# A change to a kernel

A Trainium2 kernel in raw Bass. Each change is traced through the code before it is run; then its result is given, and at the end why.

## The inputs

From the reference program:

~~~python
D_MODEL = 1024
BATCH = 1
SEQ = 1024
DEPTH = 1
DEC_BATCH = 8
DEC_SEQ = 8
PAST_LEN = 2048
PAGE_SIZE = 128
N_HEADS = 8
HEAD_DIM = 64
ATT_WIDTH = N_HEADS * HEAD_DIM
IDX_HEADS = 8
IDX_DIM = 64
TOPK_MAX = 256
Q_BLOCK = 128
HG_HEADS = 4
HG_DK = 128
HG_DV = 128
HG_QK_WIDTH = HG_HEADS * HG_DK
HG_WIDTH = HG_HEADS * HG_DV
HG_CHUNK = 64
PLE_DIM = 256
RMS_EPS = 1e-6
IN_SPLITS = (ATT_WIDTH, ATT_WIDTH, ATT_WIDTH, ATT_WIDTH, IDX_HEADS * IDX_DIM, IDX_DIM, IDX_HEADS, HG_QK_WIDTH, HG_QK_WIDTH, HG_WIDTH, HG_WIDTH, D_MODEL, D_MODEL)
N_IN = sum(IN_SPLITS)
kernel_name = "hybrid_dsa_hgrn2_gated_merge_step"
_drawn_inputs = setup_inputs
def setup_inputs(seed: int = 0) -> dict:
    key = jax.random.key(seed)
    ks = jax.random.split(key, 24)
    n_pages = PAST_LEN // PAGE_SIZE
    n_used = DEC_BATCH * n_pages
    n_phys = n_used + n_used // 4
    def nrm(k, shape, scale):
        return jax.random.normal(k, shape, jnp.float32) * scale
    perm = jax.random.permutation(ks[0], n_phys)
    page_table = perm[:n_used].reshape(DEC_BATCH, n_pages).astype(jnp.int32)
    lb_noise = nrm(ks[1], (DEPTH + 1, HG_QK_WIDTH), 0.3)
    hgrn_lb_logits = lb_noise.at[DEPTH].add(1.0)
    return {
        "x_prompt": nrm(ks[2], (BATCH, SEQ, D_MODEL), 1.0),
        "x_sample": nrm(ks[3], (DEC_BATCH, DEC_SEQ, D_MODEL), 1.0),
        "p_prompt": nrm(ks[4], (DEPTH, BATCH, SEQ, PLE_DIM), 1.0),
        "p_sample": nrm(ks[5], (DEPTH, DEC_BATCH, DEC_SEQ, PLE_DIM), 1.0),
        "cache_k": nrm(ks[6], (DEPTH, n_phys, PAGE_SIZE, N_HEADS, HEAD_DIM), 1.0),
        "cache_v": nrm(ks[7], (DEPTH, n_phys, PAGE_SIZE, N_HEADS, HEAD_DIM), 1.0),
        "cache_kidx": nrm(ks[8], (DEPTH, n_phys, PAGE_SIZE, IDX_DIM), 1.0),
        "state_hgrn": nrm(ks[9], (DEPTH, DEC_BATCH, HG_HEADS, HG_DK, HG_DV), 0.5),
        "page_table": page_table,
        "g_pre": 1.0 + nrm(ks[10], (DEPTH, D_MODEL), 0.05),
        "g_post": 1.0 + nrm(ks[11], (DEPTH, D_MODEL), 0.05),
        "w_in": nrm(ks[12], (DEPTH, D_MODEL, N_IN), D_MODEL ** -0.5),
        "hgrn_lb_logits": hgrn_lb_logits,
        "hgrn_norm_g": 1.0 + nrm(ks[13], (DEPTH, HG_DV), 0.05),
        "w_branch_a": nrm(ks[14], (DEPTH, ATT_WIDTH, D_MODEL), ATT_WIDTH ** -0.5),
        "w_branch_b": nrm(ks[15], (DEPTH, HG_WIDTH, D_MODEL), HG_WIDTH ** -0.5),
        "w_out": nrm(ks[16], (DEPTH, D_MODEL, D_MODEL), D_MODEL ** -0.5),
        "w_ple_gate": nrm(ks[17], (DEPTH, D_MODEL, D_MODEL), D_MODEL ** -0.5),
        "w_ple_proj": nrm(ks[18], (DEPTH, PLE_DIM, D_MODEL), PLE_DIM ** -0.5),
    }
def setup_inputs(seed=0):
    import zlib
    import numpy as np
    out = dict(_drawn_inputs(seed))
    spreads = {}
    factors = {}
    for name, (base, spread) in spreads.items():
        noise = np.random.default_rng([zlib.crc32(name.encode()), seed]).standard_normal(out[name].shape)
        drawn = base * np.exp(spread * noise) if base else spread * noise
        out[name] = jnp.asarray(drawn.astype(out[name].dtype))
    for name, factor in factors.items():
        out[name] = (out[name] * factor).astype(out[name].dtype)
    return out
~~~

## The kernel

This version passes the check below. Parts that the changes do not touch are left out, as marked.

~~~python
import concourse.bass as bass
from concourse import mybir
from contextlib import ExitStack
fp32 = mybir.dt.float32
bf16 = mybir.dt.bfloat16
f32r = mybir.dt.float32r
i32 = mybir.dt.int32
u8 = mybir.dt.uint8
ALU = mybir.AluOpType
ACT = mybir.ActivationFunctionType
AX = mybir.AxisListType
P = 128
D = 1024
KD = D // P
SEQ, BS, TS = 1024, 8, 8
NS = BS * TS
NPR = BS // 2
NT = SEQ + NS
QT = SEQ // P
TILES = QT + 1
H, HD = 8, 64
AW = H * HD
# ... lines 23 to 25 left out
HH = 4
PAST, PAGE = 2048, 128
NPG = PAST // PAGE
SK = PAST + NS
# ... lines 30 to 33 left out
WC = 256
NW = 2
TC = 384
LEVELS = 7
# ... lines 38 to 42 left out
def hybrid_layer(nc, x_p, x_s, p_p, p_s, ck, cv, cki, st, pt, g_pre, g_post, w_in, lbl, hg_g, w_a, w_b, w_o,
                 w_pg, w_pp, y_p, y_s, k_p, v_p, ki_p, s_p, k_s, v_s, ki_s, s_s):
    with ExitStack() as ctx:
# ... lines 46 to 60 left out
        ident = take(128)
# ... lines 62 to 69 left out
        b_of = take(8)
# ... lines 71 to 97 left out
        Z = top[0]
        moff = [P * i * (i + 1) // 2 for i in range(QT + 1)]
        def at(start):
            place = [start]
            def here(words):
                a = place[0]
                place[0] += words
                return place_at(a, words)
            return here
        NXB = 6
# ... lines 108 to 114 left out
        ZM = Z + 5 * NT
# ... lines 116 to 118 left out
        ZS = Z + 5 * NT + moff[QT] // 2 + SK // 2
        NREL, NKC, NPI = 3, 3, 4
# ... lines 121 to 171 left out
        KT = xq(HP * NT).rearrange("p (k t) -> p k t", k=HP)
        VN = xq(TILES * AW).rearrange("p (i n) -> p i n", i=TILES)
# ... lines 174 to 188 left out
        NKP, NEARLY = 8, 6
        kpage = [xk(AW) for _ in range(2)] + [xv(AW) for _ in range(4)] + near[:NKP - NEARLY]
# ... lines 191 to 194 left out
        C = HH * P
        def four(a):
            return a.rearrange("p (h t) -> p h t", h=HH)
        dec, hv = KT, VN
        xg = at(HN)
        hq = xg(HH * NT).rearrange("p (k t) -> p k t", k=HH)
        hk = xg(HH * NT).rearrange("p (k t) -> p k t", k=HH)
        xd = at(Y)
        oT = xd(HH * NT).rearrange("p (k t) -> p k t", k=HH)
# ... lines 204 to 206 left out
        S = [four(xd(C)) for _ in range(2)]
        KdS = four(xd(C))
        Am = xd(QT * C + HH * NS)
        Ap = Am[:, 0:QT * C].rearrange("p (i h t) -> p i h t", i=QT, h=HH)
        As = Am[:, QT * C:].rearrange("p (h t) -> p h t", h=HH)
        G = [dec] + [None] * LEVELS
        for l in list(range(3, LEVELS + 1)) + [1, 2]:
            n = (NT if l <= 3 else SEQ) >> l
            G[l] = xd(HH * n).rearrange("p (h n) -> p h n", h=HH)
        xh = at(ZM)
# ... lines 217 to 222 stand in the diff
        att_lo, att_hi = rounded("att_lo", Z, HP, NT), rounded("att_hi", Y + HH * NT, HP, NT)
        o_lo, o_hi = rounded("o_lo", Y, HH, NT), rounded("o_hi", HN + 4 * NT, HH, NT)
        NGL = 3
        xn = at(ZS + HP * NT + TILES * AW)
        gl = [xn(NT) for _ in range(NGL)]
        mixT = at(ZS)(KD * NT).rearrange("p (k t) -> p k t", k=KD)
        mt = at(Z + HP * NT)(NT)
# ... lines 230 to 232 left out
        UN = [xo(D) for _ in range(4)] + [xo2(D) for _ in range(4)] + [xp(D)]
# ... lines 234 to 355 left out
        def job_filled(q):
            if job_ends(q):
                return sem("unit_used"), slots[idx_jobs[q][0]][2] + 1
            return sem("slot_full"), sum(not job_ends(q_) for q_ in range(q + 1))
        def bank(b, n=1):
            return PS[:, 512 * b:512 * (b + n)]
# ... lines 362 to 368 left out
        groups = [(2 * g, 2 * g + 2) for g in range(QT // 2)] + [(QT, TILES)]
        def groups_at(l):
            return [g for g in range(len(groups)) if g < QT // 2 or l < 3]
        pair_no, q_no, k_no = {}, {}, {}
        for l in [-1] + list(range(LEVELS)):
            for g in groups_at(l):
                for i in range(*groups[g]):
                    pair_no[l, i] = len(pair_no)
        for l in range(LEVELS + 1):
            for g in groups_at(l - 1):
                q_no[l, g] = len(q_no)
# ... lines 380 to 385 stand in the diff
        def side(view, g, l, right):
            t0, t1 = tokens(g)
            half = 1 << l
            v = view[:, :, t0:t1].rearrange("p h (n b) -> p h n b", b=2 * half)
            return v[:, :, :, half:] if right else v[:, :, :, 0:half]
        def decay(g, l, right):
            t0, t1 = tokens(g)
            half = 1 << l
# ... lines 394 to 398 left out
        NX, NXT = len(smp_x), 4 * NPR
# ... lines 400 to 517 left out
        def sem(name):
            if name not in made:
                made[name] = ctx.enter_context(nc.semaphore(name))
            return made[name]
# ... lines 522 to 526 left out
        def filled(n):
# ... lines 528 to 530 left out
            return sem("slot_full"), N_PART + sum(unit_end[slots[m_][2]] != m_ for m_ in range(seg["idx"][1], n + 1))
# ... lines 532 to 535 left out
            def run(ins, s_, wait=True):
                count[s_.name] = count.get(s_.name, 0) + 1
                ins.then_inc(s_, 1)
                if wait:
                    eng.wait_ge(s_, count[s_.name])
# ... lines 541 to 573 left out
        def page_load(eng, dst, cache, b, g, s_):
            r = eng.value_load(pt_sb[0:1, b * NPG + g:b * NPG + g + 1], min_val=0, max_val=cache.shape[1] - 1)
            eng.dma_start(dst, cache[0][bass.ds(r, 1), :, :, :].rearrange("a p h d -> p (a h d)")).then_inc(s_, 16)
        def idx_load(eng, x, own, name):
            if x >= NXT:
                return
            c, p = smp_x[x]
            if x >= NPI:
                eng.wait_ge(sem("ring_full"), idx_ring["T", x - NPI] + 1)
            elif x >= 2:
                eng.wait_ge(sem("ring_full"), RB)
            for page in own:
                g, e = page // 2, page % 2
                col = (2 * p + e) * NPG + 4 * c + g
                r = eng.value_load(pt_sb[0:1, col:col + 1], min_val=0, max_val=cki.shape[1] - 1)
# ... lines 589 to 594 stand in the diff
            return freed(n) if j == 2 else (sem("chunk_free"), 2 * (n - over[0]) + j + 1)
        block = ctx.enter_context(nc.Block())
# ... lines 597 to 599 left out
        def _(sp):
# ... lines 601 to 632 left out
                  .then_inc(sem("small_load"), 16)
            sp.dma_start(pt_sb[0:1, :], pt.rearrange("(a b) g -> a (b g)", a=1)).then_inc(sem("small_load"), 16)
# ... lines 635 to 641 stand in the diff
            store(ki_s[0].rearrange("b t d -> (b t) d"), kiN[0:NS, QT, 0:64])
# ... lines 643 to 651 stand in the diff
                    n = x[0]
                    sp.wait_ge(*freed(n))
# ... lines 654 to 657 left out
            for g, (n, kind) in enumerate(kept_rows):
                if g < NOVER:
                    continue
                _k, _l, u, half, blk = slots[n]
# ... lines 662 to 670 left out
            units_to(SPLIT)
            for b in range(NGB):
# ... lines 673 to 679 stand in the diff
            sp.wait_ge(sem("unit_used"), SPLIT)
            for kind, b, x in smp_plan:
                if kind == "K":
                    n = b * NPG + x
                    if n < NEARLY:
# ... lines 685 to 691 stand in the diff
                        store(v_p[0, 0].rearrange("(i p) h d -> p i (h d)", p=P), VN[:, 0:QT, :])
                        store(v_s[0].rearrange("b t h d -> (b t) (h d)"), VN[0:NS, QT, :])
                if (kind, x) == ("S", 0) and b >= BS - HH:
                    h = b - (BS - HH)
                    sp.dma_start(hk[:, h, :], gates_d[slab["hk"] + h]).then_inc(sem("hg_rows"), 16)
                    sp.dma_start(hq[:, h, :], gates_d[slab["hq"] + h]).then_inc(sem("hg_rows"), 16)
            sp.wait_ge(sem("ring2_full"), ring_no["S", BS - 1, n_pch - 1] + 1)
# ... lines 699 to 701 left out
            sp.wait_ge(sem("ring2_full"), len(ring_no))
# ... lines 703 to 709 stand in the diff
                for g in range(ngl, min(m, len(back))):
# ... lines 711 to 716 left out
            sp.wait_ge(sem("hg_q"), len(q_no))
            sp.wait_ge(sem("hg_keys"), len(k_no))
            units_to(SPLIT + NW)
# ... lines 720 to 728 stand in the diff
            sp.wait_ge(sem("hg_state"), QT)
# ... lines 730 to 763 left out
            for b in range(2):
                sp.wait_ge(sem(f"state_stored{b}"), 16 * (BS // 2))
            sp.wait_ge(sem("stored"), 16 * stores)
        @block.gpsimd
        def _(pool):
# ... lines 769 to 856 left out
            for g, (n, kind) in enumerate(kept_rows):
# ... lines 858 to 860 left out
                if kind in SILU:
                    pool.wait_ge(*freed(n))
                    run(nc.gpsimd.tensor_tensor(gb[g % NGB], gb[g % NGB], zt[n_silu % 2], ALU.mult), sem("gate_silu"))
                    n_silu += 1
            split_to(SPLIT)
            for l in range(LEVELS):
                half, blk = 1 << l, 2 << l
# ... lines 868 to 882 left out
            for n in range(BS * NPG):
                if n >= NVP:
                    pool.wait_ge(sem("vpage_used"), n - NVP + 1)
                page_load(pool, vpage[n % NVP], cv, n // NPG, n % NPG, sem(f"vpage_load{n % NVP // 2}"))
            pool.wait_ge(sem("hg_decay_rows"), 16 * HH)
            for l in range(LEVELS):
                if l >= 1:
                    pool.wait_ge(sem("hg_decay"), l)
                for g in groups_at(l):
                    pool.wait_ge(sem("hg_pairs"), pair_no[l, groups[g][1] - 1] + 1)
                    kl = side(hk, g, l, False)
                    run(nc.gpsimd.tensor_tensor(kl, kl, decay(g, l, True), ALU.mult), sem("hg_keys"))
            for k in range(HP):
                pool.wait_ge(sem(f"gate_load{k % NGL}"), 16 * (k // NGL + 1))
                run(nc.gpsimd.tensor_tensor(attT[:, k, :], attT[:, k, :], gl[k % NGL], ALU.mult), sem("att_gated"))
# ... lines 898 to 900 left out
                                            ALU.subtract), sem("att_split"))
# ... lines 902 to 908 stand in the diff
            for k in range(2):
# ... lines 910 to 924 left out
        def _(pe):
            mm = nc.tensor.matmul
            tr = nc.tensor.transpose
            pe.wait_ge(sem("first_consts"), 1)
            def do_slot(n):
                kind, layout, u, half, blk = slots[n]
# ... lines 931 to 966 left out
            def idx_job(q):
                n, j = idx_jobs[q]
                _k, _l, u, half, _b = slots[n]
# ... lines 970 to 1001 left out
            def dense_part(n, j, a, b):
                kind, layout, u, half, blk = slots[n]
# ... lines 1004 to 1021 left out
            def first_turns(r):
# ... lines 1023 to 1028 left out
                elif r == 2:
                    pe.wait_ge(sem("wis_ready"), 2)
                    o = ring()
                    tr(o[0:H, 0:NS], wis[0:NS, QT, :], ident[0:NS, 0:NS]).then_inc(sem("ring_full"), 1)
                else:
                    pe.wait_ge(sem("ring_free"), 3)
                    o = ring()
                    mm(o[0:NS, 0:NS], rep_h[0:H, :], wT[0:H, :], start=True, stop=True).then_inc(sem("ring_full"), 1)
            for kind, x, part in mixed:
# ... lines 1038 to 1041 left out
                elif kind == "I":
# ... lines 1043 to 1047 left out
                    w, t = min(512, P * (i + 1) - c), P * (i - FIRST_SEL)
                    mm(o[:, 0:w], qi2[:, h, t:t + P], ki_hi[:, 0, c:c + w], start=True, stop=False)
# ... lines 1050 to 1056 stand in the diff
                        last = tr(o[:, P * g:P * g + P], pgi[x % NPI][:, g, :, :].rearrange("p e d -> p (e d)"), ident)
                    last.then_inc(sem("ring_full"), 1)
                elif kind == "S":
# ... lines 1060 to 1069 left out
                    mm(o[:, 0:w], q_hi, k_lo, start=False, stop=True).then_inc(sem("ring_full"), 1)
                elif kind == "W":
# ... lines 1072 to 1080 left out
                    mm(o, w_hi_, r_lo, start=False, stop=p == NPR - 1).then_inc(sem("idx_weighed"), 1)
# ... lines 1082 to 1122 left out
            for e in plan:
# ... lines 1124 to 1133 left out
                elif kind == "A":
# ... lines 1135 to 1138 left out
                    for j in range(i + 1):
                        for h in range(2):
                            last = mm(o[64 * h:64 * h + 64, 0:P], VN[:, j, HD * (2 * k + h):HD * (2 * k + h) + HD],
                                      PTp[h][:, j, :], start=j == 0, stop=j == i, skip_group_check=True)
# ... lines 1143 to 1149 stand in the diff
                    last.then_inc(sem("ring2_full"), 1)
                elif kind == "S":
# ... lines 1152 to 1155 left out
                    if b == 0 and x == 0:
                        pe.wait_ge(sem("queries_spread"), 1)
# ... lines 1158 to 1173 left out
                elif kind == "V":
# ... lines 1175 to 1177 left out
                    for j in range(4 * x, min(4 * x + 4, NPB)):
# ... lines 1179 to 1181 left out
                        for k in range(HP):
                            r = P if j < NPG else NS
                            v_ = vpage[n % NVP] if j < NPG else VN[0:NS, QT, :]
                            last = mm(bank(7)[32 * k:32 * k + 32, 0:P], PTs[x % PTC][0:r, j - 4 * x, 32 * k:32 * k + 32],
                                      v_[0:r, P * k:P * k + P], start=j == 0, stop=j == NPG, skip_group_check=True)
                        last.then_inc(sem("vpage_used") if j < NPG else sem("smp_pv"), 1)
                elif kind == "O":
                    pe.wait_ge(sem("smp_outm"), b + 1)
                    mm(ring2(e)[:, 0:HP * TS], outm, row_of, start=True, stop=True).then_inc(sem("ring2_full"), 1)
# ... lines 1191 to 1201 stand in the diff
                    if half >= 32:
                        for s0 in range(0, P, 2 * half):
                            s1, s2 = s0 + half, s0 + 2 * half
                            last = mm(o[s0:s1, h, s1:s2], hk[:, h, P * i + s0:P * i + s1], hq[:, h, P * i + s1:P * i + s2],
                                      start=True, stop=True, skip_group_check=True)
                    else:
                        last = mm(o[0:r, h, 0:r], hk[:, h, t], hq[:, h, t], start=True, stop=True)
                last.then_inc(sem("hg_pairs"), 1)
# ... lines 1210 to 1217 left out
            for l in [-1] + list(range(LEVELS)):
                for g in groups_at(l):
                    if l >= 0:
                        pe.wait_ge(sem("hg_q"), q_no[l, g] + 1)
                    if l >= 1:
                        pe.wait_ge(sem("hg_keys"), k_no[l, g] + 1)
                    for i in range(*groups[g]):
                        pairs(l, i)
                    if l in (0, 1):
                        if (l, g) == (0, 0):
                            pe.wait_ge(sem("hg_value_rows"), 16 * HH)
                        turned = l * len(groups) + g
                        if turned < TILES:
                            turn_values(turned)
            def turn_keys(n, i):
                r, t = rows_of(i), slice(P * i, P * i + rows_of(i))
                if n >= 3:
                    pe.wait_ge(sem("hg_kd_kept"), n)
# ... lines 1236 to 1238 left out
                last.then_inc(sem("hg_kd_turned"), 1)
            def update(i):
                pe.wait_ge(sem("hg_kd_kept"), i + 2)
                if i >= 2:
                    pe.wait_ge(sem("hg_state"), i - 1)
                u_ = four(bank(5 + i % 2))
# ... lines 1245 to 1247 left out
            def chunk_out(i):
                t = slice(P * i, P * i + P)
# ... lines 1250 to 1252 left out
                o = four(bank(3 + i % 2))
                for h in range(HH):
# ... lines 1255 to 1294 stand in the diff
            n0 = seg["merge"][0]
            def square_sum(h):
                pe.wait_ge(sem("hn_squares"), h + 1)
                o = slot_ps(n0 + h)
                for j, (t0, tn) in enumerate(T_CHUNKS):
                    last = mm(o[:, 512 * j:512 * j + tn], ones, sg[h % 2][:, t0:t0 + tn], start=True, stop=True)
# ... lines 1301 to 1401 left out
        def _(act):
# ... lines 1403 to 1406 left out
            def hn_high(i):
# ... lines 1408 to 1410 left out
                run(A(hn_hi[:, :, t], o[:, :, 0:r], ACT.Copy), sem("hn_high"))
# ... lines 1412 to 1416 left out
            def job_high(q):
# ... lines 1418 to 1420 left out
                if slots[n][0] == "ki":
# ... lines 1422 to 1424 left out
                    run(A(kiT[64:128, t], o[0:64, 0:tn], ACT.Copy), sem("ki_kept"))
# ... lines 1426 to 1428 left out
                for e, (hi, _lo, p_) in enumerate(qi_pieces(q)):
                    run(A(hi, p_, ACT.Copy), sem("qi_high") if e else ch)
# ... lines 1431 to 1445 left out
            def keep(n):
                kind, layout, u, half, blk = slots[n]
# ... lines 1448 to 1470 left out
            run(A(new_hi, kiT[:, SEQ:NT], ACT.Copy), sem("ki_kept"))
            act.wait_ge(sem("small_load"), 16 * 4)
# ... lines 1473 to 1482 stand in the diff
                    act.wait_ge(*chunk_full(n, j))
                    if g >= NGB and j == 0:
                        act.wait_ge(sem(f"gate_stored{g % NGB}"), 16 * (g // NGB))
                    run(A(gb[g % NGB][:, t0:t0 + tn], bank(j)[:, 0:tn], ACT.Copy if slots[n][0] == "hv" else ACT.Sigmoid),
                        chunk_free(n, j)[0])
                elif kind == "R":
# ... lines 1489 to 1492 left out
                    elif x == 1:
                        run(A(kiN[:, 6:QT, :], o[:, 0:2 * KIW].rearrange("p (i n) -> p i n", i=2), ACT.Copy), ch)
                        run(A(kiN[0:NS, QT, :], o[0:NS, 2 * KIW:3 * KIW], ACT.Copy), sem("ring_free"))
                    elif x == 2:
                        run(A(wT[0:H, :], o[0:H, 0:NS], ACT.Copy), sem("ring_free"))
                    else:
                        run(A(Wm[0:NS, :], o[0:NS, 0:NS], ACT.Copy), sem("ring_free"))
# ... lines 1500 to 1505 left out
                    run(A(rel[x % NREL][:, 0:w], o[:, 0:w], ACT.Relu, scale=HD ** -0.5), sem("ring_free"))
# ... lines 1507 to 1513 stand in the diff
                    if x < NREL:
# ... lines 1515 to 1519 left out
                elif kind == "C":
                    c, w = chunks_s[x]
                    act.wait_ge(sem("idx_weighed"), NPR * (x + 1))
                    run(A(isc_s[0:NS, c:c + w], bank(6 + x % 2)[0:NS, 0:w], ACT.Copy), sem("idx_sample_kept"))
# ... lines 1524 to 1526 left out
            for g, (n, kind) in enumerate(kept_rows):
# ... lines 1528 to 1537 left out
                elif kind == "hk":
                    run(A(d0, p0, ACT.Sigmoid, scale=-1.0), ch)
                    run(A(d1, p1, ACT.Sigmoid, scale=-1.0), ch)
                    run(A(gb[g % NGB], gb[g % NGB], ACT.Copy, scale=omlb[:, h:h + 1]), sem("hk_ready"))
# ... lines 1542 to 1563 left out
            for i in range(TILES):
                r = rows_of(i)
                act.wait_ge(sem("k_turned"), i + 1)
                run(A(KN[0:r, i, :], bank(6 + i % 2)[0:r, :], ACT.Copy), sem("k_kept"))
# ... lines 1568 to 1571 left out
            for e in plan:
# ... lines 1573 to 1583 left out
                elif e in ring_no and keeper(e) == "act":
                    ring_copy(act, run, lambda o, i: A(o, i, ACT.Copy), e)
            for i in range(TILES):
# ... lines 1587 to 1592 stand in the diff
                if 2 <= i < QT:
                    act.wait_ge(sem("hg_update"), i - 1)
                dst = KdN[i % 2] if i < QT else KdS
                run(A(dst[0:r, :, :], four(kd_bank(n))[0:r, :, :], ACT.Copy), sem("hg_kd_kept"))
            keep_keys(0, QT)
            keep_keys(1, 0)
# ... lines 1599 to 1611 stand in the diff
                act.wait_ge(sem("hn_sum"), h + 1)
                if h >= 2:
# ... lines 1614 to 1618 left out
            for h in range(HH):
                if h >= 2:
                    act.wait_ge(sem("hn_sum"), h - 1)
                run(A(sg[h % 2], oT[:, h, :], ACT.Square), sem("hn_squares"))
# ... lines 1623 to 1625 left out
            for h in range(HH):
                act.wait_ge(sem("gated"), h + 1)
                run(A(o_hi[:, h, :], oT[:, h, :], ACT.Copy), sem("o_high"))
            for blk in range(KD):
                act.wait_ge(sem("merged"), KD + blk + 1)
                run(A(mix_hi[blk // 4][:, blk % 4, :], mixT[:, blk, :], ACT.Copy), sem("mix_high"))
# ... lines 1632 to 1637 left out
            def h_high(i):
                act.wait_ge(sem("h_turned"), i + 1)
                o = bank(2 * (i % 2), 2).rearrange("p (k t) -> p k t", k=KD)
                for j in range(2):
                    run(A(tile(mix_hi[j], i), o[:, 4 * j:4 * j + 4, 0:rows_of(i)], ACT.Copy), sem("h_high"))
            for b in range(2):
                act.wait_ge(sem(f"state_stored{b}"), 16 * (BS // 2))
            for c in range(4):
                for i in range(TILES):
                    n, r = TILES * c + i, rows_of(i)
                    act.wait_ge(*filled_out(n, UO, sem("u_full")))
                    u_ = UN[i][0:r, WC * c:WC * c + WC]
                    run(A(u_, bank(4 + n % 4)[0:r, 0:WC], ACT.Copy), sem("u_kept"))
                    run(A(gjunk[0:r, :], u_, ACT.Square, scale=D ** -0.5, accum_out=gss[0:r, 4 * i + c:4 * i + c + 1]),
                        ch if c < 3 else sem("u_squares"))
                    if c == 0:
                        act.wait_ge(sem("p_turned"), i + 1)
                        o = bank(i % 2).rearrange("p (k t) -> p k t", k=4)
                        run(A(tile(pT_hi, i), o[:, 0:2, 0:r], ACT.Copy), sem("p_high"))
# ... lines 1657 to 1668 left out
        def _(dve):
# ... lines 1670 to 1678 left out
            def norm_rows(i):
                r, x_ = rows_of(i), xt[i % NXB][0:rows_of(i), :]
                dve.wait_ge(sem("x_root"), i + 1)
                run(V.reciprocal(rs[0:r, TILES + i:TILES + i + 1], rs[0:r, i:i + 1]), ch)
                run(V.scalar_tensor_tensor(out=x_, in0=x_, scalar=rs[0:r, TILES + i:TILES + i + 1], in1=gpre[0:r, :],
                                           op0=ALU.mult, op1=ALU.mult), sem("x_normed"))
# ... lines 1685 to 1694 left out
            for kind, x in early:
# ... lines 1696 to 1704 left out
                if (kind, x) == ("J", 8):
                    dve.wait_ge(*job_kept(6))
                    run(V.tensor_copy(ki_hi[:, 0, :], kiT[:, 0:SEQ]), sem("ki_split"))
# ... lines 1708 to 1712 left out
            run(V.tensor_scalar(omlb, lb, -1.0, 1.0, ALU.mult, ALU.add), sem("omlb_ready"))
            dve.wait_ge(sem("consts_done"), 1)
            dve.wait_ge(sem("ring_free"), 2)
            run(V.tensor_scalar(wis[:, 0:QT, :], kiN[:, 0:QT, 64:KIW], H ** -0.5, None, ALU.mult), sem("wis_ready"))
            run(V.tensor_scalar(wis[0:NS, QT, :], kiN[0:NS, QT, 64:KIW], H ** -0.5, None, ALU.mult), sem("wis_ready"))
# ... lines 1718 to 1745 left out
            for kind, x, part in mixed:
                if kind == "B":
                    spread()
                elif kind == "I":
# ... lines 1750 to 1756 left out
                    else:
                        run(V.scalar_tensor_tensor(out=dst, in0=src, scalar=wis[:, i, h:h + 1], in1=dst, op0=ALU.mult,
                                                   op1=ALU.add), sem("idx_summed"))
# ... lines 1760 to 1792 left out
            def bias(j):
# ... lines 1794 to 1804 left out
                run(V.tensor_scalar(dst, eq, -1.0, BIG, ALU.add, ALU.mult), sem("topk_bias"))
# ... lines 1806 to 1813 left out
            for h in range(H):
                p0 = 64 * (h % 2)
                src = qT[p0:p0 + 64, h // 2, SEQ:NT].rearrange("p (b q) -> p b q", b=BS)
                run(V.tensor_copy(Qz[p0:p0 + 64, h // 2, :, h % 2, :], src), ch if h < H - 1 else sem("queries_spread"))
            dve.wait_ge(sem("causal_bias"), 1)
            dve.wait_ge(sem("unit_used"), SPLIT)
            for e in plan:
                kind, b, x = e
                if kind == "R":
# ... lines 1823 to 1827 left out
                    run(V.tensor_tensor_reduce(out=p_[:, 0:nk], in0=bank(2 * (b % 2), 2)[:, 0:nk],
                                               in1=mb_p[:, moff[i]:moff[i + 1]], scale=-1.0, scalar=HUGE,
                                               op0=ALU.add, op1=ALU.min, accum_out=nm[:, b % 4:b % 4 + 1]), sem("att_max"))
                elif kind == "N":
# ... lines 1832 to 1835 left out
                    run(V.tensor_scalar(p_, p_, rinv[:, q:q + 1], None, ALU.mult), sem("att_normed"))
                elif (kind, x) == ("X", 0):
                    run(V.tensor_reduce(snm, smx[:, 0:5], AX.X, ALU.min), sem("smp_max"))
                elif kind == "M":
# ... lines 1840 to 1843 left out
                    run(V.scalar_tensor_tensor(out=outm, in0=bank(7)[:, 0:P], scalar=sri, in1=head_of, op0=ALU.mult,
                                               op1=ALU.mult), sem("smp_outm"))
                elif e in ring_no and keeper(e) == "dve":
                    ring_copy(dve, run, V.tensor_copy, e)
            def decays(l):
                n = G[l + 1].shape[2]
                two = G[l][:, :, 0:2 * n].rearrange("p h (n two) -> p h n two", two=2)
                run(V.tensor_tensor(G[l + 1], two[:, :, :, 0], two[:, :, :, 1], ALU.mult), sem("hg_decay"))
# ... lines 1852 to 1856 left out
            def scale(l, g):
                if l == 0:
                    t = slice(*tokens(g))
                    run(V.tensor_tensor(hq[:, :, t], hq[:, :, t], dec[:, :, t], ALU.mult), sem("hg_q"))
                else:
                    q = side(hq, g, l - 1, True)
                    run(V.tensor_tensor(q, q, decay(g, l - 1, False), ALU.mult), sem("hg_q"))
            def collect(l, i):
                r = rows_of(i)
                n = pair_no[l, i]
                dve.wait_ge(sem("hg_pairs"), n + 1)
                o = four(bank(n % 3))[0:r, :, 0:r]
                a_ = Ap[:, i, :, :] if i < QT else As[0:NS, :, :]
                if l < 0:
                    run(V.tensor_tensor(a_, o, ident[0:r, 0:r].unsqueeze(1).broadcast_to([r, HH, r]), ALU.mult),
# ... lines 1872 to 1887 stand in the diff
            dve.wait_ge(sem("hv_kept"), TILES)
# ... lines 1889 to 1899 stand in the diff
                u_ = four(bank(5 + i % 2))
                for h in range(HH):
# ... lines 1902 to 1918 stand in the diff
                                           op1=ALU.mult), ch)
                g = gate_no["norm", h]
                dve.wait_ge(sem(f"gate_load{g % NGL}"), 16 * (g // NGL + 1))
                run(V.tensor_tensor(oT[:, h, :], oT[:, h, :], gl[g % NGL], ALU.mult), sem("gated"))
                run(V.memset(stat[0:1, 1:2], 0.0), sem("gate_used"))
            def mix(m):
                n, g = seg["merge"][0] + m, gate_no["mix", m]
                kind, _l, _u, half, blk = slots[n]
# ... lines 1927 to 1929 left out
                for j, (p_, d_) in enumerate(t_parts(n, mixT[:, blk, :] if kind == "ya" else mt)):
                    run(V.tensor_tensor(d_, p_, g_parts[j][1], ALU.mult), free_sem["dve", n % 2] if j else ch)
# ... lines 1932 to 1947 left out
            def h_low(i):
                dve.wait_ge(sem("h_high"), 2 * i + 2)
                o = bank(2 * (i % 2), 2).rearrange("p (k t) -> p k t", k=KD)
                for j in range(2):
                    half = slice(4 * j, 4 * j + 4)
                    run(V.tensor_tensor(tile(mix_lo, i)[:, half], o[:, half, 0:rows_of(i)],
                                        tile(mix_hi[j], i).bitcast(fp32), ALU.subtract), ch if j == 0 else sem("h_split"))
            for b in range(2):
                dve.wait_ge(sem(f"state_stored{b}"), 16 * (BS // 2))
# ... lines 1957 to 1962 left out
            for i in range(TILES):
                r = rows_of(i)
                dve.wait_ge(sem("u_squares"), i + 1)
                run(V.tensor_reduce(gsum[0:r, i:i + 1], gss[0:r, 4 * i:4 * i + 4], AX.X, ALU.add), sem("out_mean"))
# ... lines 1967 to 1973 left out
                run(V.tensor_tensor(h, h, xr[i % 2][0:r, :], ALU.add), sem("h_ready"))
            h_low(TILES - 3)
            for c in range(4):
                for i in range(TILES):
# ... lines 1978 to 1981 left out
                    run(V.tensor_tensor(y, y, s_, ALU.add), sem("out_y"))
# ... lines 1983 to 2005 left out
~~~

## The check

Each version is built for the chip and then run in the instruction-level simulator with its race detector on. The run must end, and the outputs must be finite and agree with the reference within bounds. A version can fail by a data race, a semaphore race, a deadlock, NaN or inf, wrong values, a read of memory that it has not written, or a refusal by the build. The simulator fills memory that was never written with NaN and refuses most reads of bytes that still belong to an earlier tile.

## Change 1, to the kernel above

~~~diff
--- before.py
+++ after.py
@@ -217,6 +217,10 @@
         S0 = [four(xh(C)) for _ in range(2)]
         hvm = [xh(C) for _ in range(2)]
         S1 = [four(xh(C)) for _ in range(2)]
+        xh = at(ZS)
+        Hz = xh(HH * BS * 32).rearrange("p (h b q) -> p h b q", h=HH, b=BS)
+        o_rows = xh(2 * P)
+        BATCHES = (0, 4, 1, 5, 2, 6, 3, 7)
         xs_ = at(HN)
         sg = [xs_(NT) for _ in range(2)]
         gt = [xs_(NT) for _ in range(2)]
@@ -380,6 +384,7 @@
                 if l >= 1:
                     k_no[l, g] = len(k_no)
         NPAIR = len(pair_no)
+        n_low = sum(l < 5 for l, _i in pair_no)
         def tokens(g):
             a, b = groups[g]
             return P * a, P * (b - 1) + rows_of(b - 1)
@@ -589,6 +594,8 @@
                 eng.dma_start(pgi[x % NPI][:, g, e, :], cki[0][bass.ds(r, 1), :, :].rearrange("a p d -> p (a d)"))\
                    .then_inc(sem(f"{name}{x % NPI}"), 16)
         SP_PAGES, POOL_PAGES, ACT_PAGES = (0, 1, 2, 3), (4, 5), (6, 7)
+        def idx_pages(n):
+            return 16 * (len(SP_PAGES) + len(ACT_PAGES)) * len(range(n, NXT, NPI)) if n < NPI else 0
         def chunk_full(n, j):
             return filled(n) if j == 2 else (sem("chunk_full"), 2 * (n - over[0]) + j + 1)
         def chunk_free(n, j):
@@ -635,7 +642,7 @@
             units_to(3)
             sp.wait_ge(sem("small_load"), 16 * 4)
             for x in range(2):
-                idx_load(sp, x, SP_PAGES, "idx_pages_sp")
+                idx_load(sp, x, SP_PAGES, "key_pages")
             units_to(seg_unit["gates"] + 1)
             sp.wait_ge(sem("ring_free"), 2)
             store(ki_p[0, 0].rearrange("(i p) d -> p i d", p=P), kiN[:, 0:QT, 0:64])
@@ -643,9 +650,9 @@
             for kind, x, part in mixed:
                 if kind == "B":
                     for x_ in range(2, NPI):
-                        idx_load(sp, x_, SP_PAGES, "idx_pages_sp")
+                        idx_load(sp, x_, SP_PAGES, "key_pages")
                 elif kind == "T":
-                    idx_load(sp, x + NPI, SP_PAGES, "idx_pages_sp")
+                    idx_load(sp, x + NPI, SP_PAGES, "key_pages")
                 elif kind == "D" and (x[1], part[0]) == (0, 0):
                     units_to(slots[x[0]][2] + 3)
                 elif kind == "E" and x[1] == 2:
@@ -673,7 +680,7 @@
                 sp.wait_ge(sem(f"gate_stored{b}"), 16 * len(range(b, NK, NGB)))
             sp.wait_ge(sem("topk_bias"), NJ)
             for n in range(NEARLY):
-                page_load(sp, kpage[n], ck, 0, n, sem(f"kpage_load{n}"))
+                page_load(sp, kpage[n], ck, 0, n, sem(f"key_pages{n}"))
             sp.wait_ge(sem("k_kept"), TILES)
             store(k_p[0, 0].rearrange("(i p) h d -> p i (h d)", p=P), KN[:, 0:QT, :])
             store(k_s[0].rearrange("b t h d -> (b t) (h d)"), KN[0:NS, QT, :])
@@ -685,7 +692,7 @@
                         continue
                     if n >= NKP:
                         sp.wait_ge(sem("ring2_full"), ring_no["K", (n - NKP) // NPG, (n - NKP) % NPG] + 1)
-                    page_load(sp, kpage[n % NKP], ck, b, x, sem(f"kpage_load{n % NKP}"))
+                    page_load(sp, kpage[n % NKP], ck, b, x, sem(f"key_pages{n % NKP}"))
                     if n == NKP - 1:
                         for n_ in (seg["v"][1] - 1, seg["v"][1] - 2):
                             sp.wait_ge(*freed(n_))
@@ -703,7 +710,7 @@
             for h in range(HH):
                 sp.dma_start(hvT[:, h, :], gates_d[slab["hv"] + h]).then_inc(sem("hg_value_rows"), 16)
             for b in range(2):
-                sp.dma_start(S0[b], st[0, b].rearrange("h k v -> k h v")).then_inc(sem(f"state_load{b}"), 16)
+                sp.dma_start(S0[b], st[0, BATCHES[b]].rearrange("h k v -> k h v")).then_inc(sem(f"state_load{b}"), 16)
             ngl = 0
             def gates_to(m):
                 nonlocal ngl
@@ -720,9 +727,10 @@
             gates_to(HP)
             for b in range(BS):
                 sp.wait_ge(sem("hg_sstate"), b + 1)
-                sp.dma_start(s_s[0, b].rearrange("h k v -> k h v"), S1[b % 2]).then_inc(sem(f"state_stored{b % 2}"), 16)
+                sp.dma_start(s_s[0, BATCHES[b]].rearrange("h k v -> k h v"), S1[b % 2])\
+                  .then_inc(sem(f"state_stored{b % 2}"), 16)
                 if b + 2 < BS:
-                    sp.dma_start(S0[b % 2], st[0, b + 2].rearrange("h k v -> k h v"))\
+                    sp.dma_start(S0[b % 2], st[0, BATCHES[b + 2]].rearrange("h k v -> k h v"))\
                       .then_inc(sem(f"state_load{b % 2}"), 16)
                 if b == 5:
                     gates_to(HP + NGL)
@@ -902,7 +910,7 @@
             pool.wait_ge(sem("hg_state"), QT)
             pool.wait_ge(sem("hg_sstate"), BS)
             pool.wait_ge(sem("hg_out_kept"), QT)
-            pool.wait_ge(sem("hg_last_kept"), 1)
+            pool.wait_ge(sem("hg_last_kept"), 2)
             split_to(SPLIT + 6)
             pool.wait_ge(sem("wpp_load"), 16 * 2)
             pool.wait_ge(sem("unit_used"), SPLIT + 4)
@@ -1050,7 +1058,7 @@
                     mm(o[:, 0:w], qi2[:, h, t:t + P], ki_lo[:, 0, c:c + w], start=False, stop=True)\
                         .then_inc(sem("ring_full"), 1)
                 elif kind == "T":
-                    pe.wait_ge(sem(f"idx_pages_sp{x % NPI}"), 16 * (len(SP_PAGES) + len(ACT_PAGES)) * (x // NPI + 1))
+                    pe.wait_ge(sem(f"key_pages{x % NPI}"), 16 * (len(SP_PAGES) + len(ACT_PAGES)) * (x // NPI + 1))
                     pe.wait_ge(sem(f"idx_pages_pool{x % NPI}"), 16 * len(POOL_PAGES) * (x // NPI + 1))
                     o = ring()
                     for g in range(4):
@@ -1143,7 +1151,7 @@
                     last.then_inc(sem("ring2_full"), 1)
                 elif kind == "K":
                     n = b * NPG + x
-                    pe.wait_ge(sem(f"kpage_load{n % NKP}"), 16 * (n // NKP + 1))
+                    pe.wait_ge(sem(f"key_pages{n % NKP}"), idx_pages(n % NKP) + 16 * (n // NKP + 1))
                     o = ring2(e).rearrange("p (k t) -> p k t", k=HP)
                     for k in range(HP):
                         last = tr(o[:, k, :], kpage[n % NKP][:, P * k:P * k + P], ident)
@@ -1191,11 +1199,13 @@
             for e in latest.values():
                 pe.wait_ge(*ring_kept(e))
             pe.wait_ge(sem("hg_rows"), 16 * 2 * HH)
+            def pair_kept(n):
+                return (sem("hg_pairs_kept"), n + 1) if n < n_low else (sem("hg_high_pairs_kept"), n - n_low + 1)
             def pairs(l, i):
                 r, t = rows_of(i), slice(P * i, P * i + rows_of(i))
                 n = pair_no[l, i]
                 if n >= 3:
-                    pe.wait_ge(sem("hg_pairs_kept"), n - 2)
+                    pe.wait_ge(*pair_kept(n - 3))
                 o = four(bank(n % 3))
                 half = 1 << max(l, 0)
                 for h in range(HH):
@@ -1255,40 +1265,53 @@
                     mm(o[:, h, :], hv[:, i, P * h:P * h + P], Ap[:, i, h, :], start=True, stop=False)
                     last = mm(o[:, h, :], S[i % 2][:, h, :], hq[:, h, t], start=False, stop=True)
                 last.then_inc(sem("hg_out"), 1)
-            def sample_state(b):
-                pe.wait_ge(sem(f"state_load{b % 2}"), 16 * (b // 2 + 1))
-                o = four(bank(0))
+            def sample_pair(n):
+                for m in (n, n + 1):
+                    pe.wait_ge(sem(f"state_load{m % 2}"), 16 * (m // 2 + 1))
+                    for h in range(HH):
+                        last = mm(bank(0)[32 * h:32 * h + 32, P * (m % 2):P * (m % 2) + P], Hz[:, h, BATCHES[m], :],
+                                  S0[m % 2][:, h, :], start=False, stop=n == BS - 2, skip_group_check=True)
+                if n == BS - 2:
+                    last.then_inc(sem("hg_sout"), 1)
+                if n >= 2:
+                    pe.wait_ge(sem("hg_sstate"), n)
+                pe.wait_ge(sem("hg_values"), n + 2)
                 for h in range(HH):
-                    last = mm(o[:, h, TS * b:TS * b + TS], S0[b % 2][:, h, :],
-                              hq[:, h, SEQ + TS * b:SEQ + TS * b + TS], start=False, stop=b == BS - 1,
-                              skip_group_check=True)
-                if b == BS - 1:
-                    last.then_inc(sem("hg_sout"), 1)
-                if b >= 2:
-                    pe.wait_ge(sem("hg_sstate"), b - 1)
-                pe.wait_ge(sem("hg_values"), b + 1)
-                u_ = four(bank(2 if b % 2 else 7))
-                for h in range(HH):
-                    last = mm(u_[:, h, :], KdS[0:NS, h, :], hvm[b % 2][0:NS, P * h:P * h + P], start=True, stop=True)
-                last.then_inc(sem("hg_supdate"), 1)
+                    for e in range(2):
+                        t = slice(32 * e, 32 * e + 32)
+                        last = mm(four(bank(2 if e else 7))[:, h, :], KdS[t, h, :], hvm[e][t, P * h:P * h + P], start=True,
+                                  stop=True)
+                        if h == HH - 1:
+                            last.then_inc(sem("hg_supdate"), 1)
+            def turn_sample_out():
+                pe.wait_ge(sem("hg_last_kept"), 1)
+                for g in range(2):
+                    last = tr(bank(0)[:, P * (2 + g):P * (3 + g)], o_rows[:, P * g:P * g + P], ident)
+                last.then_inc(sem("hg_sout"), 1)
             pe.wait_ge(sem("hg_keys"), k_no[3, QT // 2] + 1)
             turn_keys(0, QT)
             pe.wait_ge(sem("hg_keys"), k_no[LEVELS, 0] + 1)
             turn_keys(1, 0)
-            pe.wait_ge(sem("hg_pairs_kept"), NPAIR)
+            pe.wait_ge(*pair_kept(n_low - 1))
+            pe.wait_ge(*pair_kept(NPAIR - 1))
             pe.wait_ge(sem("hv_kept"), TILES)
             pe.wait_ge(sem("hg_q"), len(q_no))
             pe.wait_ge(sem("hg_keys"), len(k_no))
-            for h in range(HH):
-                mm(four(bank(0))[:, h, 0:NS], hv[0:NS, QT, P * h:P * h + P], As[0:NS, h, :], start=h == 0,
-                   stop=False, skip_group_check=True)
+            pe.wait_ge(sem("queries_spread"), 2)
+            for g in range(2):
+                for h in range(HH):
+                    mm(bank(0)[32 * h:32 * h + 32, P * g:P * g + P], As[0:NS, h, 32 * g:32 * g + 32],
+                       hv[0:NS, QT, P * h:P * h + P], start=g == 0, stop=False, skip_group_check=True)
             for i in range(QT):
                 if i + 1 < QT:
                     turn_keys(i + 2, i + 1)
+                if i % 2 == 0:
+                    sample_pair(i)
                 update(i)
-                sample_state(i)
+                if i == QT - 1:
+                    turn_sample_out()
                 chunk_out(i)
-            pe.wait_ge(sem("hg_last_kept"), 1)
+            pe.wait_ge(sem("hg_last_kept"), 2)
             pe.wait_ge(sem("hg_out_kept"), QT)
             pe.wait_ge(sem("hg_state"), QT)
             pe.wait_ge(sem("hg_sstate"), BS)
@@ -1473,10 +1496,10 @@
             first_pages = [(x, (page,)) for x in range(2) for page in ACT_PAGES]
             for kind, x, part in mixed:
                 if kind == "I" and x % 4 == 3 and first_pages:
-                    idx_load(act, *first_pages.pop(0), "idx_pages_sp")
+                    idx_load(act, *first_pages.pop(0), "key_pages")
                 if kind == "B":
                     for x_ in range(2, NPI):
-                        idx_load(act, x_, ACT_PAGES, "idx_pages_sp")
+                        idx_load(act, x_, ACT_PAGES, "key_pages")
                 elif kind == "E":
                     n, j = x
                     g, (t0, tn) = n - over[0], T_CHUNKS[j]
@@ -1507,7 +1530,7 @@
                 elif kind == "T":
                     o = ring()
                     run(A(kc_hi[x % NKC], o, ACT.Copy), sem("smp_high"))
-                    idx_load(act, x + NPI, ACT_PAGES, "idx_pages_sp")
+                    idx_load(act, x + NPI, ACT_PAGES, "key_pages")
                 elif kind == "S":
                     o = ring()
                     w = chunks_s[smp_x[x][0]][1]
@@ -1587,6 +1610,21 @@
                 r = rows_of(i)
                 act.wait_ge(sem("hv_turned"), i + 1)
                 run(A(hv[0:r, i, :], bank(3 + i % 2)[0:r, :], ACT.Copy), sem("hv_kept"))
+            act.wait_ge(sem("hg_queries_zero"), 1)
+            act.wait_ge(sem("hg_q"), q_no[3, QT // 2] + 1)
+            for b in range(BS):
+                q = TS * (b % 4)
+                run(A(Hz[:, :, b, q:q + TS], hq[:, :, SEQ + TS * b:SEQ + TS * b + TS], ACT.Copy),
+                    ch if b < BS - 1 else sem("queries_spread"))
+            for l in (5, 6):
+                half = 1 << l
+                for i in range(QT):
+                    n = pair_no[l, i]
+                    act.wait_ge(sem("hg_pairs"), n + 1)
+                    for s0 in range(0, P, 2 * half):
+                        rows, cols = slice(s0, s0 + half), slice(s0 + half, s0 + 2 * half)
+                        run(A(Ap[rows, i, :, cols], four(bank(n % 3))[rows, :, cols], ACT.Copy),
+                            ch if s0 + 2 * half < P else sem("hg_high_pairs_kept"))
             def keep_keys(n, i):
                 r = rows_of(i)
                 act.wait_ge(sem("hg_kd_turned"), n + 1)
@@ -1599,13 +1637,18 @@
             for i in range(QT):
                 if i + 1 < QT:
                     keep_keys(i + 2, i + 1)
+                else:
+                    act.wait_ge(sem("hg_sout"), 1)
+                    run(A(o_rows, bank(0)[:, 0:2 * P], ACT.Copy), sem("hg_last_kept"))
+                    act.wait_ge(sem("hg_sout"), 2)
+                    turned = bank(0)[:, 2 * P:4 * P].rearrange("p (g h t) -> p g h t", g=2, h=HH)
+                    run(A(oT[:, :, SEQ:NT].rearrange("p h (g t) -> p g h t", g=2), turned, ACT.Copy),
+                        sem("hg_last_kept"))
                 act.wait_ge(sem("hg_out"), i + 1)
                 run(A(oT[:, :, P * i:P * i + P], four(bank(3 + i % 2)), ACT.Copy), sem("hg_out_kept"))
                 if 2 <= i < 2 + HP:
                     act.wait_ge(sem("att_gated"), i - 1)
                     run(A(att_hi[:, i - 2, :], attT[:, i - 2, :], ACT.Copy), sem("att_high"))
-            act.wait_ge(sem("hg_sout"), 1)
-            run(A(oT[:, :, SEQ:NT], four(bank(0))[:, :, 0:NS], ACT.Copy), sem("hg_last_kept"))
             act.wait_ge(sem("hg_state"), QT)
             act.wait_ge(sem("hg_sstate"), BS)
             def rescale(h):
@@ -1872,16 +1915,19 @@
                         sem("hg_pairs_kept"))
                     return
                 half = 1 << l
-                if 2 * half == P:
-                    run(V.tensor_copy(a_[0:half, :, half:P], o[0:half, :, half:P]), sem("hg_pairs_kept"))
-                    return
                 cols = [v.rearrange("p h (n b) -> p h n b", b=2 * half)[:, :, :, half:]
                         for v in (a_, levelm[0:r, l, :, 0:r], o)]
                 run(V.copy_predicated(*cols), sem("hg_pairs_kept"))
             for l in [-1] + list(range(LEVELS)):
+                if l == 3:
+                    dve.wait_ge(sem("hg_keys"), k_no[1, len(groups) - 1] + 1)
+                    run(V.memset(Hz, 0.0), sem("hg_queries_zero"))
                 for g in groups_at(l):
-                    for i in range(*groups[g]):
-                        collect(l, i)
+                    if l < 5:
+                        for i in range(*groups[g]):
+                            collect(l, i)
+                    else:
+                        dve.wait_ge(sem("hg_pairs"), pair_no[l, groups[g][1] - 1] + 1)
                     scale(l + 1, g)
                     if l >= 2 and g == 1:
                         decays(l)
@@ -1889,11 +1935,24 @@
             def values(b):
                 if b >= 2:
                     dve.wait_ge(sem("hg_supdate"), b - 1)
-                run(V.tensor_scalar(hvm[b % 2][0:NS, :], hv[0:NS, QT, :], b_of[0:NS, b:b + 1], None, ALU.mult),
+                t, b_ = slice(32 * (b % 2), 32 * (b % 2) + 32), BATCHES[b]
+                run(V.tensor_scalar(hvm[b % 2][t, :], hv[t, QT, :], b_of[t, b_:b_ + 1], None, ALU.mult),
                     sem("hg_values"))
             values(0)
             values(1)
+            def sample_update(b):
+                dve.wait_ge(sem("hg_supdate"), b + 1)
+                if b >= 2:
+                    dve.wait_ge(sem(f"state_stored{b % 2}"), 16 * (b // 2))
+                u_, g_ = four(bank(2 if b % 2 else 7)), SEQ // TS + BATCHES[b]
+                for h in range(HH):
+                    run(V.scalar_tensor_tensor(out=S1[b % 2][:, h, :], in0=S0[b % 2][:, h, :],
+                                               scalar=G[3][:, h, g_:g_ + 1], in1=u_[:, h, :],
+                                               op0=ALU.mult, op1=ALU.add), ch if h < HH - 1 else sem("hg_sstate"))
             for i in range(QT):
+                if i % 2 == 0:
+                    for b in (i, i + 1):
+                        sample_update(b)
                 dve.wait_ge(sem("hg_update"), i + 1)
                 if i >= 1:
                     dve.wait_ge(sem("hg_out"), i)
@@ -1902,17 +1961,9 @@
                     run(V.scalar_tensor_tensor(out=S[(i + 1) % 2][:, h, :], in0=S[i % 2][:, h, :],
                                                scalar=G[LEVELS][:, h, i:i + 1], in1=u_[:, h, :], op0=ALU.mult,
                                                op1=ALU.add), ch if h < HH - 1 else sem("hg_state"))
-                b = i
-                dve.wait_ge(sem("hg_supdate"), b + 1)
-                if b >= 2:
-                    dve.wait_ge(sem(f"state_stored{b % 2}"), 16 * (b // 2))
-                u_ = four(bank(2 if b % 2 else 7))
-                for h in range(HH):
-                    run(V.scalar_tensor_tensor(out=S1[b % 2][:, h, :], in0=S0[b % 2][:, h, :],
-                                               scalar=G[3][:, h, SEQ // TS + b:SEQ // TS + b + 1], in1=u_[:, h, :],
-                                               op0=ALU.mult, op1=ALU.add), ch if h < HH - 1 else sem("hg_sstate"))
-                if b + 2 < BS:
-                    values(b + 2)
+                if i % 2 == 0 and i + 2 < BS:
+                    values(i + 2)
+                    values(i + 3)
             def norm(h):
                 dve.wait_ge(sem("hn_rescale"), h + 1)
                 run(V.scalar_tensor_tensor(out=oT[:, h, :], in0=oT[:, h, :], scalar=hgg, in1=gt[h % 2], op0=ALU.mult,
~~~

### Trace

1. Hunks in order.
- Layout: `Hz` (1024 words) and `o_rows` (256 words) placed at `ZS`; `BATCHES` added.
- `n_low` counts the pairs with l < 5.
- `idx_pages(n)`, and the renaming of `idx_pages_sp*` and `kpage_load*` to shared `key_pages*` (SP, ACT, PE).
- SP: state loads and stores indexed by `BATCHES`.
- Pool: `hg_last_kept` wait goes from 1 to 2.
- PE: `pair_kept`, `sample_pair` (banks 0, 7, 2) before `update`, `turn_sample_out`, and new opening matmuls into bank 0.
- ACT: copies into `Hz`, pair copies for l = 5 and 6 into `Ap`, `o_rows`, turned output into `oT`.
- DVE: memset of `Hz`, no `collect` for l >= 5, half-width `values`, `sample_update` in pairs.

2. Shared `key_pages`. NXT = 4 * NPR = 16 and NPI = 4, so `idx_pages(0..3)` = 16 * 6 * 4 = 384, and 0 for n = 4..7. PE "T" waits run 96, 192, 288, 384. The "K" wait for n = 0 is 400, for n = 8 it is 416, for the last trip (n = 127, slot 7) it is 256. Could a K page feed a "T" wait? SP issues the first K page only after `sp.wait_ge(sem("topk_bias"), NJ)`, which follows the index scores and so the T turns. The counts close.

3. `Hz` at `ZS`. `gl` starts at `ZS + HP * NT + TILES * AW`, which suggests that `KT` (alias `dec`) begins at `ZS`; the start of `xq` is left out. If so, `Hz` covers part of `dec`. The last Pool read of `dec` is the level-0 key product, numbered `k_no[1, g]`. DVE waits for `k_no[1, len(groups) - 1] + 1` before the memset at l = 3, and its own `scale(0)` and `scale(1)` are past. The body of `decay` is left out, but the wait fits a per-level `G[l]`. Nothing printed contradicts it.

4. `Hz` copies on ACT. For b = 5, q = 8 * 1 = 8, so columns 8:16 receive tokens SEQ+40:SEQ+48. The sample queries are final at `q_no[3, 4]`, which ACT awaits. The last copy increments `queries_spread`, already at 1 from DVE. With a per-engine `count`, ACT's own wait is >= 1 and passes at once, leaving only the last copy unawaited on ACT; no later ACT line reads it. PE waits for 2, and ACT's increment is ordered behind DVE's through `hg_queries_zero`. The definition of `count` is left out.

5. High pairs. For l = 5, ACT copies rows 0:32 with cols 32:64, then rows 64:96 with cols 96:128; only the second increments `hg_high_pairs_kept`. For l = 6 a single copy takes rows 0:64, cols 64:128, and increments. That is one increment per pair, in `pair_no` order. PE at n = n_low waits `hg_pairs_kept` n_low-2; at n_low+3 it waits high >= 1. Is ACT's `Ap[:, 0]` write behind DVE's l = 4 write of tile 0? That was pair n_low-8, and PE had waited for n_low-3 before issuing pair n_low. Ordered. Bank n%3 has only one reader at a time.

6. Bank 0 accumulation. The g = 0 matmuls have `start=True`, one per quadrant 32h; each clears the whole 2 KiB bank in its own quadrant, as the Trainium skill's PSUM page states. The g = 1 matmuls then find clear bits and overwrite. `sample_pair` adds on columns P*(m%2): m even gives batches 0..3, m odd gives 4..7, matching `As` columns 32g. Arithmetic is right.

7. State update operands. `values(b)` writes `hvm[b%2]` rows 32*(b%2) onward, batch `BATCHES[b]`, whose tokens lie in that half. The matmul reads `KdS[t, h, :]` and `hvm[e][t, ...]` on the same 32 rows. `hg_supdate` rises to n+1 after e = 0, h = 3, then to n+2. `hg_values` n+2 is met by `values(n)` and `values(n+1)`. For n = 2, `hg_sstate` >= 2 comes from `sample_update(0)` and `(1)`. No circular wait.

8. Who orders the `KdS` bytes? ACT writes them in `keep_keys(0, QT)`: `dst = KdN[i % 2] if i < QT else KdS`, incrementing `hg_kd_kept` to 1. Before the change the reader was `sample_state(i)`, called after `update(i)`, whose first line is `pe.wait_ge(sem("hg_kd_kept"), i + 2)`; trip 0 therefore waited for 2. Now trip 0 runs `turn_keys(2, 1)`, `sample_pair(0)`, `update(0)`. The wait for 2 comes after the read.

9. Does another wait cover it? `turn_keys` waits for `hg_kd_kept` only `if n >= 3`; here n = 2. Its three omitted lines sit between that guard and the increment and must hold the output and the transposes. `sample_pair(0)` waits for `state_load0` >= 16, `state_load1` >= 16 and `hg_values` >= 2; `n >= 2` is false. DVE's `values` depends on `hv_kept`, which ACT increments before `keep_keys`. The earlier PE waits are `pair_kept(n_low - 1)`, `pair_kept(NPAIR - 1)`, `hv_kept`, `hg_q`, `hg_keys` and `queries_spread` 2.

10. Position on ACT: the copies run `hv_kept`, the `Hz` copies, the l = 5, 6 copies, and only then `keep_keys(0, QT)`. So the strongest wait, `hg_high_pairs_kept` complete, marks a point just before the `KdS` copy. `hg_q` and `hg_keys` come from DVE and Pool, whose printed loops do not wait for `hg_kd_kept`. `hg_kd_turned` runs from PE to ACT, the wrong direction. Engines are independent and synchronise only through semaphores, by the Trainium skill's architecture page. PE's read of `KdS[t, h, :]` in trip 0 is thus unordered with ACT's write. Trips 2, 4 and 6 are covered by the earlier `update`.

11. Same reordering, PSUM side: `sample_pair(0)` writes banks 7 and 2. `kd_bank` is left out, so whether key turn 0 or 1 sits in bank 7 cannot be settled; the `KdS` race stands without it.

12. Output tail. ACT at i = 7 waits `hg_sout` 1 (from `sample_pair(6)`), copies `o_rows`, and increments `hg_last_kept` to 1; PE then transposes into columns 256:512 and raises `hg_sout` to 2. `update(7)` needs `hg_kd_kept` 9, reached in ACT's trip 6 by `keep_keys(8, 7)`. No deadlock. SP reloads `S0[b%2]` after `hg_sstate` b+1, which follows the PE reads of it.

13. Weighing: counts, layout and arithmetic hold as far as printed. The fault met first is the `KdS` read in `sample_pair(0)`, moved ahead of the only wait on `hg_kd_kept` that covered it. The missing order exists on every schedule, so the race detector should report it. On an early read the bytes could also be unwritten or stale, but the forecast is a data race between ACT's copy and PE's matmul.

Verdict before the run: it fails with a data race (chance of passing: 6 in 100).

### Result

The version failed with a data race.

~~~text
RaceCondition: Single-core race (core 0)
READ(buf116_194) without proper synchronization with prior op WRITE(buf116_194) which is Activation instruction #700, but this READ is only synchronized with Activation instructions through #699.
Prior Instruction I-20847 : ACT Activation wait:S[hg_kd_turned]>=1 out=[dt.float32@buf116_194_set:[[512, 64], [1, 512]]] in=[dt.float32@PS_set+3584:[[4096, 64], [1, 512]], 0, 1, 0] func=ActivationFunctionType.Copy  update:S[hg_kd_kept]++1
Current Instruction I-15262 :  PE Matmult wait:S[hg_values]>=2 out=[dt.float32@PS_set+3584:[[4096, 128], [1, 128]]] in=[dt.float32@buf127_205_set:[[512, 32], [1, 128]], dt.float32@buf116_194_set:[[512, 32], [1, 128]]] start_tensor_calc=True stop_tensor_calc=True tile_size=(32, 128) tile_position=(0, 0) 
~~~

## Trying a fix

Steps 8 to 10 of the trace found it: `buf116_194` is `KdS`, Activation #700 is `keep_keys(0, QT)`, and I-15262 is the first update matmul of `sample_pair(0)`. `PS_set+3584` is bank 7 on both sides, which settles step 11. The pair needs `update`'s wait on `hg_kd_kept`.

~~~diff
--- before.py
+++ after.py
@@ -1277,4 +1277,5 @@
                     pe.wait_ge(sem("hg_sstate"), n)
                 pe.wait_ge(sem("hg_values"), n + 2)
+                pe.wait_ge(sem("hg_kd_kept"), n + 2)
                 for h in range(HH):
                     for e in range(2):
~~~

For n = 0 the wait for 2 puts both early key copies before the matmuls, so `KdS` is written, bank 7 is read out, and bank 2 is safe should key turn 1 lie there. It is the wait that `update(n)` makes next, and turn n + 1 is already issued, so no circular wait arises. The remaining risk is a fault that the first one hid, in the output tail or in left-out lines; the printed counts there close. Chance of passing: 85 in 100.

The patched version passed the check.

The run confirms that the wait closes the reported race; the patched version was not run on a chip. It asks for more than the reported race needs: the reported copy is count 1, while `n + 2` also holds the first update matmuls behind key turn 1's copy. Whether bank 2 needs that second count rests on the left-out `kd_bank`.

## Why change 1 failed

Engines are ordered only by semaphores, as the Trainium skill's architecture overview states. Before the change, the `hg_kd_kept` wait on the first line of `update(0)` stood ahead of `sample_state(0)` and covered both its read of `KdS` and its write of bank 7. A chip could be harmed too, through stale or unwritten `KdS` bytes, or through the bank collision that the PSUM page says raises an error (not run).

The trace in hindsight. The forecast was right. Steps 8 to 10 decided it, and they hold: the read moved ahead of the only covering wait, and no other wait replaced it. Step 11 stopped at the left-out `kd_bank`; the message settles key turn 0, and the patched version's wait covers that bank as well. Which bank key turn 1 uses stays unprinted. Steps 3 and 4 rest partly on left-out lines (`xq`, `decay`, `count`), and step 9 infers the content of three omitted lines. The passing run is consistent with these readings in the simulator.

To carry over. When a block is moved ahead of another on one engine's queue, list the waits inside the block it used to follow. Then check, for the first trip and for the later ones, that each operand it reads and each buffer or PSUM bank it writes is still ordered, by a wait or a chain of waits, after the other engine's last conflicting access.
